# A change to a kernel

A Trainium2 kernel in Tile. Each change is traced through the code before it is run; then its result is given, and at the end why.

## The inputs

From the reference program:

~~~python
D_MODEL = 2048
BATCH = 1
SEQ = 512
DEPTH = 1
HEAD_DIM = 128
N_HEADS = D_MODEL // HEAD_DIM
N_HEADS_A = N_HEADS // 2
N_HEADS_B = N_HEADS - N_HEADS_A
WIDTH_A = N_HEADS_A * HEAD_DIM
WIDTH_B = N_HEADS_B * HEAD_DIM
DIL_CONFIGS = ((128, 1), (512, 4), (2048, 16))
DIL_BLOCK = 128
NSA_KV_GROUPS = 2
NSA_HPG = N_HEADS_B // NSA_KV_GROUPS
KV_WIDTH_B = NSA_KV_GROUPS * HEAD_DIM
CMP_BLOCK = 32
CMP_STRIDE = 16
CMP_HIDDEN = 2 * HEAD_DIM
SEL_BLOCK = 64
SEL_TOP_N = 16
SEL_FORCED_LOCAL = 2
SEL_Q_CHUNK = 64
FORCE_BONUS = 1.0e3
WIN_SIZE = 512
WIN_BLOCK = 128
N_GATES = 3
FFN_HIDDEN = -(-(8 * D_MODEL) // (3 * 256)) * 256
RMS_EPS = 1e-6
NEG_INF = -1e30
COL_SIZES = (WIDTH_A, WIDTH_A, WIDTH_A,
             WIDTH_B,
             KV_WIDTH_B, KV_WIDTH_B,
             KV_WIDTH_B, KV_WIDTH_B,
             KV_WIDTH_B, KV_WIDTH_B,
             N_HEADS_B * N_GATES)
P_IN = sum(COL_SIZES)
kernel_name = "hybrid_dilated_nsa_swiglu_block"
def setup_inputs(seed: int = 0) -> dict:
    key = jax.random.key(seed)
    ks = jax.random.split(key, 20)
    f32 = jnp.float32
    nrm = lambda k, shape, fan_in: jax.random.normal(k, shape, f32) * (fan_in ** -0.5)
    gain = lambda k, shape: 1.0 + 0.02 * jax.random.normal(k, shape, f32)
    return {
        "x": jax.random.normal(ks[0], (BATCH, SEQ, D_MODEL), f32),
        "norm1_g": gain(ks[1], (DEPTH, D_MODEL)),
        "w_in": nrm(ks[2], (DEPTH, D_MODEL, P_IN), D_MODEL),
        "cmp_pe_k": 0.1 * jax.random.normal(ks[3], (DEPTH, CMP_BLOCK, HEAD_DIM), f32),
        "cmp_w1_k": nrm(ks[4], (DEPTH, CMP_BLOCK * HEAD_DIM, CMP_HIDDEN), CMP_BLOCK * HEAD_DIM),
        "cmp_w2_k": nrm(ks[5], (DEPTH, CMP_HIDDEN, HEAD_DIM), CMP_HIDDEN),
        "cmp_pe_v": 0.1 * jax.random.normal(ks[6], (DEPTH, CMP_BLOCK, HEAD_DIM), f32),
        "cmp_w1_v": nrm(ks[7], (DEPTH, CMP_BLOCK * HEAD_DIM, CMP_HIDDEN), CMP_BLOCK * HEAD_DIM),
        "cmp_w2_v": nrm(ks[8], (DEPTH, CMP_HIDDEN, HEAD_DIM), CMP_HIDDEN),
        "grp_norm_a": gain(ks[9], (DEPTH, WIDTH_A)),
        "grp_norm_b": gain(ks[10], (DEPTH, WIDTH_B)),
        "w_out": nrm(ks[11], (DEPTH, WIDTH_A + WIDTH_B, D_MODEL), WIDTH_A + WIDTH_B),
        "norm2_g": gain(ks[12], (DEPTH, D_MODEL)),
        "w_gate": nrm(ks[13], (DEPTH, D_MODEL, FFN_HIDDEN), D_MODEL),
        "w_up": nrm(ks[14], (DEPTH, D_MODEL, FFN_HIDDEN), D_MODEL),
        "w_down": nrm(ks[15], (DEPTH, FFN_HIDDEN, D_MODEL), FFN_HIDDEN),
        "final_g": gain(ks[16], (D_MODEL,)),
    }
def setup_inputs(seed=0):
    import zlib
    import numpy as np
    out = dict(_drawn_inputs(seed))
    spreads = {}
    factors = {'norm1_g': 2.71,
     'cmp_pe_k': 8.0,
     'grp_norm_a': 15.389,
     'grp_norm_b': 15.802,
     'norm2_g': 5.2,
     'final_g': 8.433,
     'cmp_pe_v': 3.109}
    for name, (base, spread) in spreads.items():
        noise = np.random.default_rng([zlib.crc32(name.encode()), seed]).standard_normal(out[name].shape)
        drawn = base * np.exp(spread * noise) if base else spread * noise
        out[name] = __import__('jax').numpy.asarray(drawn.astype(out[name].dtype))
    for name, factor in factors.items():
        out[name] = (out[name] * factor).astype(out[name].dtype)
    return out
~~~

## The kernel

This version passes the check below. Parts that the changes do not touch are left out, as marked.

~~~python
import math
from collections import deque
from contextlib import ExitStack
import numpy as np
import concourse.bass as bass
import concourse.tile as tile
from concourse import mybir
from concourse._compat import with_exitstack
F32 = mybir.dt.float32
F32R = mybir.dt.float32r
AF = mybir.ActivationFunctionType
OP = mybir.AluOpType
S = 512
# ... lines 14 to 16 left out
NH = 8
# ... lines 18 to 36 left out
M = 7
MC = 128 * M
def pair_units(x, y, i):
    return [("pair", x, y, i, n) for n in range(4)]
def plan():
# ... lines 42 to 44 left out
        for half in range(2):
# ... lines 46 to 56 left out
    for half in (1, 0):
        p += [("out", nb, half) for nb in (range(KB) if half else PASS2)]
# ... lines 59 to 63 left out
IN_OFF = {"ks": OFF_KS, "kw": OFF_KW, "vs": OFF_VS, "vw": OFF_VW, "qb": OFF_QB, "qa": OFF_QA,
          "ka": OFF_KA, "va": OFF_VA}
@with_exitstack
def block_kernel(ctx: ExitStack, tc: tile.TileContext, xt, wst, wdn, smalls, wg, w2c, bias, ident_in, out):
# ... lines 68 to 70 left out
    pe, act, dve, pool_e, sp = nc.tensor, nc.scalar, nc.vector, nc.gpsimd, nc.sync
    base = ctx.enter_context(tc.tile_pool(name="base", bufs=1))
    wp = ctx.enter_context(tc.tile_pool(name="wp", bufs=1))
    ps = ctx.enter_context(tc.tile_pool(name="ps", bufs=1, space=bass.MemoryType.PSUM))
    mem = ctx.enter_context(tc.tile_pool(name="mem", bufs=1, space=bass.MemoryType.DRAM))
    kept_o = [mem.tile([128, S], F32, name=f"o{i}") for i in range(KB)]
    kept_hs = [mem.tile([128, S], F32, name=f"res{nb}") for nb in range(KB)]
    kept_acc = mem.tile([128, 2, S], F32, name="squares")
# ... lines 79 to 88 left out
    slot = {x: base.tile([128, KB * S + 64], F32R, name="a" + x) for x in "hl"}
    ah = slot["h"][:, MH:MH + KB * S].rearrange("p (a b) -> p a b", b=S)
    al = slot["l"][:, ML:ML + KB * S].rearrange("p (a b) -> p a b", b=S)
# ... lines 92 to 94 left out
    warm = ps.tile([128, 512], F32, tag="misc", name="warm")
    for _ in range(12):
# ... lines 97 to 100 left out
    RB = 5
    def load_to(n):
        while state["dma"] < min(n, len(units)):
            u = state["dma"]
            t = wp.tile([128, 1024], F32, tag="raw", name="raw", bufs=RB)
            for k in range(2 if u < TWO else 1):
                c = slice(512 * k, 512 * k + 512) if u < TWO else slice(0, 1024)
                sp.dma_start(t[:, c], wst[u][:, c])
# ... lines 109 to 117 stand in the diff
    lag = deque()
    def wsplit(even):
        return both(wp, 512, MH if even else WH, tag="w", name="w", bufs=5)
    class Job:
# ... lines 122 to 124 left out
        def first(self):
# ... lines 126 to 130 left out
            for h, l, src, sign in self.parts():
                act.activation(h, src, AF.Copy, scale=sign)
        def parts(self):
            at = 0
            for src, sign in self.src() if self.pieces else [(self.src(), 1.0)]:
                c = slice(at, at + src.shape[-1])
                at = c.stop
                yield self.h[:, c], self.l[:, c], src, sign
        def second(self):
            for h, l, src, sign in self.parts():
                if sign < 0:
# ... lines 142 to 146 left out
    class Twin:
# ... lines 148 to 153 left out
        def first(self):
# ... lines 155 to 166 left out
    PAIR = ("P1", "P5", "P2", "P6", "X", "P7", "P3", "Y", "P4")
# ... lines 168 to 227 left out
    pos = {"half": 0}
# ... lines 229 to 240 left out
    def later(n, f):
        i = len(lag)
        while i and lag[i - 1][0] > pos["half"] + n:
            i -= 1
        lag.insert(i, (pos["half"] + n, f))
# ... lines 246 to 279 left out
    class Spread:
        def __init__(self, col):
            self.col, self.n = col, col.shape[-1]
        def __call__(self, copy=True, tag="misc", bufs=1, room=False):
            pb = ps.tile([128, 512], F32, tag=tag, name="prb", bufs=bufs)
            for t in range(self.n):
                pe.matmul(pb[:, 128 * t:128 * t + 128], self.col[:, t:t + 1].to_broadcast([128, 128]), ident,
# ... lines 287 to 289 left out
            if not copy:
                return pb
            act.activation(self.r[:, :128 * self.n], pb[:, :128 * self.n], AF.Copy)
# ... lines 293 to 295 left out
    def split_act(i, src, gain, n=0):
# ... lines 297 to 300 left out
        if n:
            later(n, low)
# ... lines 303 to 305 left out
    ap_ = attn.enter_context(tc.tile_pool(name="attn", bufs=1))
    AREAS = {"T2": (32, 0), "T3": (0, 0), "T4": (0, 32)}
    def area(tag, dtype=F32R):
        front, behind = AREAS[tag]
        n = 2 * M * 256
        return ap_.tile([128, front + n + behind], dtype, tag=tag, name=tag)[:, front:front + n]
    early = {n: area(n, d) for n, d in (("T2", F32R), ("T3", F32), ("T4", F32))}
    osb = {}
    gates = ap_.tile([128, 4, 32], F32, name="gates")[:, :, :24]
    kc = sm[:, SM_PK:SM_PK + 64]
    cmp_ = ExitStack()
    cp = cmp_.enter_context(tc.tile_pool(name="cmp", bufs=1))
    kvs = cp.tile([128, 2, 2, 16, 2, 2, 32], F32R, name="kvs")
    wgs = early["T2"][:, :KB * 48].rearrange("p (a i b) -> p a i b", i=2, b=24)
    xsq, wgt = early["T3"][:, :S], early["T3"][:, S:S + KB * 24].rearrange("p (a b) -> p a b", b=24)
    w2 = base.tile([128, S], F32, tag="r", name="w2", bufs=2).rearrange("p (a b) -> p a b", a=4)
    hids = {0: cp.tile([128, 256], F32, name="hids")}
    hidt = {0: cp.tile([128, 2, 1, 64], F32, name="hidt")}
    LO, HI = slice(0, 256), slice(256, 512)
# ... lines 325 to 342 stand in the diff
        if k:
            dve.tensor_tensor(xsq, xsq, t, op=OP.add)
    for k in range(KB):
        x = xc.pop(k)
        split_act(k, x, sm[:, SM_G1 + k:SM_G1 + k + 1])
        later(0 if k < KB - 1 else -1, lambda k=k, x=x: square(k, x))
# ... lines 349 to 354 left out
        run_unit([(pc[n], ah[:, k, :], al[:, k, :], k == 0, k == KB - 1) for n in range(4)])
# ... lines 356 to 358 left out
    split_to(pos["half"] + 4)
    r1 = Rsqrt(tokens(xsq), D)
    pg = ps.tile([128, 512], F32, tag="o", name="pg")
# ... lines 362 to 368 left out
    def kv_low():
        if pend:
            l, u, h = pend.pop()
# ... lines 372 to 378 stand in the diff
        tv = kv_src[0].rearrange("p (i c) -> p i c", i=16)
        c = (SM_PK, SM_PV)[s] + 16 * v
        u = cp.tile([128, S], F32, tag="ku", name="ku", bufs=3)
        uv = u.rearrange("p (i c) -> p i c", i=16)
        n = 32 - v
        if v:
            pool_e.memset(uv[:, :, 31:], 0.0)
# ... lines 386 to 389 left out
        pend.append((l, uv, h))
    kv_src = [None]
    for s in range(2):
        for g in range(2):
            for v in range(2):
                tasks.append(lambda s=s, g=g, v=v: kv_part(s, g, v))
# ... lines 396 to 398 left out
    raw = []
    def mix_load(i):
# ... lines 401 to 404 left out
        if i in (4, 6):
            t = late["pool"].tile([128, 2 * S + 64], F32, tag="qb" if i == 4 else "qa", name="mxy")
            x, y = t[:, :S], t[:, S:2 * S]
        else:
            x, y = (late["pool"].tile([128, S], F32, tag="e3", name="mx") if p is late else
                    ap_.tile([128, S], F32, tag="slots", name="mx") if p is ap_ else
                    cp.tile([128, S], F32, tag="ku", name="mx", bufs=3)
                    for p in ((ap_, late) if i == 5 else (ap_, cp) if i % 2 else (cp, cp)))
        mix_in[i] = x, y
        pool_e.dma_start(x, xt[i])
        pool_e.dma_start(y, xt[M + i])
    def raw_load():
        for n, tag in enumerate(("ka", "va")):
            t = late["pool"].tile([128, 2 * S + 64], F32, tag=tag, name="raw1")[:, :2 * S]
            raw.append(t.rearrange("p (i h c) -> p i h c", h=2, c=256))
            for i in range(2):
                pool_e.dma_start(t[:, S * i:S * i + S], xt[2 * n + i])
# ... lines 422 to 475 left out
            if hooks[0] > 1:
                mixes.popleft()()
# ... lines 478 to 484 stand in the diff
        t = gated[0]
        p = ps.tile([128, 4, 128], F32, tag="misc", name="pgt")
# ... lines 487 to 492 left out
    def w1_unit(n):
        s, i = divmod(n, 8)
        if n == 0:
            hid[0] = ps.tile([128, 512], F32, tag="t", name="phid", bufs=2)
            hid[1] = ps.tile([128, 512], F32, tag="t", name="phid", bufs=2)
        p = hid[s]
        for k in range(2):
            h, l = next_half()
            for a in range(2):
# ... lines 502 to 504 left out
                pe.matmul(p[:, :256], kvs[:, s, v, r, :, :, :], wh, start=(q == 0), stop=False, skip_group_check=True)
                pe.matmul(p[:64, :256], kvs[:, s, v, r, 0, :, :], wl, start=False, stop=(q == 31),
# ... lines 507 to 513 stand in the diff
        for hb in range(2):
            for i in range(2):
                pe.matmul(pt[:, 64 * hb:64 * hb + 64], hids[s][:, 128 * hb:128 * hb + 128],
                          ident[:, 64 * i:64 * i + 64], start=(i == 0), stop=(i == 1))
        if s:
            hidt[1] = late["pool"].tile([128, 384], F32, tag="e1", name="hidt").rearrange(
# ... lines 520 to 530 left out
        p2 = ps.tile([128, 512], F32, tag="misc", name="pcmp")
# ... lines 532 to 545 left out
    def in_unit(p, half, between=0):
        subs = [(p, ah[:, 8 * half + k, :], al[:, 8 * half + k, :], half == 0 and k == 0,
                 half == 1 and k == 7) for k in range(8)]
# ... lines 549 to 552 left out
    def compression(n):
        for _ in range(n):
# ... lines 555 to 558 left out
    def kvq(tag):
        return ap_ if tag[1] in "sw" else late["pool"]
    def pair_unit(x, y, at=None):
        a, b = proj_block(), proj_block()
        dve.memset(b[:, HI], 0.0)
        place_of = {"P1": (a, LO), "P2": (a, LO), "P3": (a, HI),
                    "P6": (b, LO), "P7": (b, LO), "P4": (b, LO), "P5": (b, HI)}
        operand = {"P1": "B11", "P2": "B21", "P3": "B22", "P4": "T4", "P5": "T1", "P6": "T2", "P7": "T3"}
        s = ap_.tile([128, 2, 256], F32, tag="slots", name="slots")
        def add(o, p, q):
            dve.tensor_tensor(o, p, q, op=OP.add)
        for name in PAIR:
# ... lines 571 to 581 left out
            for part in (range(4), range(4, M)):
                h, l = next_half()
                now_in[0] = 1
                for n, k in enumerate(part):
                    w = slice(128 * n, 128 * n + 128)
                    mm(p[:, c], h[:, w], l[:, w], th[:, k, :], tl[:, k, :], name == "P1" and k == 0,
                       name in ("P3", "P4") and k == M - 1)
                if part.stop < M:
                    side_hook[0](1)
            if name == "P1":
# ... lines 592 to 595 left out
            elif name == "P6":
                add(s[:, 0, :], s[:, 1, :], b[:, LO])
            elif name == "P7":
                add(b[:, HI], s[:, 1, :], b[:, LO])
            elif name == "P3":
                add(a[:, HI], a[:, HI], s[:, 0, :])
                x(a)
            elif name == "P4":
                now_in[0] = 0
                y(b)
            if at:
                at(name)
            if name != "P4":
# ... lines 609 to 615 stand in the diff
            dve.scalar_tensor_tensor(t, p, scale, r1, op0=OP.mult, op1=OP.mult)
        if tag == "ks":
            kv["all"] = ap_.tile([128, KALL], F32R, tag="kall", name="kall")
        if tag in ("ks", "kw"):
            h, l = (kv["all"][:, at:at + S] for at in K_AT[tag])
        else:
            h, l = both(kvq(tag), S, MH if tag[0] == "k" else WH, tag=tag, name=tag)
        def parts():
            act.activation(h, t, AF.Copy)
            dve.tensor_tensor(l, t, h.bitcast(F32), op=OP.subtract)
            if tag == "kw":
                fh, fl = (kv["all"][:, at:at + 128] for at in K_FRONT)
                act.activation(fh, t[:, :128], AF.Copy)
                dve.tensor_tensor(fl, t[:, :128], fh.bitcast(F32), op=OP.subtract)
        if side_hook[0] is step:
            cur["after"].append(parts)
# ... lines 632 to 639 stand in the diff
        p = ps.tile([128, 512], F32, tag="misc", name="pv")
        for b in range(4):
            pe.transpose(p[:, 128 * b:128 * b + 128], t[:, 128 * b:128 * b + 128], ident)
        h, l = both(kvq(tag), S, WH, tag=tag, name=tag)
        act.activation(h, p, AF.Copy)
# ... lines 645 to 654 stand in the diff
            self.gate, self.o, self.first, self.last, self.done = gate, o, first, last, done
            self.e = {}
            self.rows = []
            self.begin = now[0] + {"sel": 2, "dil": 3.5}.get(kind, 1.5)
            self.s_steps = ([lambda: self.s([3])] + [lambda t=t: self.joint(t) for t in (2, 1, 0)] if kind == "sel" else
                            [lambda: self.s([3]), lambda: self.s([2]),
                             lambda: self.s([1, 0] if kind == "dil" else [1])])
            self.t_steps = [self.cmp_t, self.cmp_pv] if kind == "cmp" else [
                lambda: self.t([3]), lambda: (self.t([2]), self.t([1, 0])), self.pv]
        def scaled(self, rows, tiles=(), n=0):
# ... lines 665 to 669 left out
            self.rows.append(f)
            later(now_in[0] + n, f)
# ... lines 672 to 679 left out
        def room(self, t):
            n = (512, 384, 384)[3 - t]
            e = late["pool"].tile([128, n], F32, tag=f"e{t}", name="e")
# ... lines 683 to 685 left out
                    self.e[u] = e[:, o:o + 128 * (u + 1)]
                o += 128 * (u + 1)
        def soft(self, todo, then=None):
# ... lines 689 to 698 stand in the diff
                for a, p, t, (m, den) in todo:
                    et = a.e[:, t, :8 * t + 7] if a.kind == "cmp" else a.e[t]
                    act.activation(et, et, AF.Exp, bias=m, scale=-1.0, accum_out=den)
                own = {}
                for a, p, t, (m, den) in todo:
                    if a.kind != "cmp":
                        own.setdefault(a, []).append((t, rows(a, t, den)))
                for a, fs in own.items():
                    a.scaled(lambda fs=fs: [f() for _, f in fs], [t for t, _ in fs])
                if then:
                    then()
            cur["after"].append(exps)
        def stats(self):
            st = late["pool"].tile([128, 4], F32, tag="st", name="st", bufs=4)
            return [(st[:, 2 * c:2 * c + 1], st[:, 2 * c + 1:2 * c + 2]) for c in range(2)]
        def s(self, tiles):
            p = ps.tile([128, 512], F32, tag="sc", name="psc", bufs=2)
# ... lines 716 to 720 left out
            for t, st in zip(tiles, self.stats()):
# ... lines 722 to 724 left out
                todo.append((self, p[:, o:o + 128 * (t + 1)], t, st))
                o += n
            self.soft(todo)
        def joint(self, t):
            p = ps.tile([128, 512], F32, tag="sc", name="psc", bufs=2)
            c, w = self.cmp, self.win
# ... lines 731 to 736 left out
            if t == 2:
                c.e = late["pool"].tile([128, 4, 32], F32, tag="ec", name="ec")
                c.st = late["pool"].tile([128, 8], F32, tag="stc", name="stc", bufs=2)
# ... lines 740 to 743 left out
            if t == 1:
                pe.matmul(p[:, n:n + 32], q[:, 384:], c.k, start=True, stop=True)
                todo.append((c, p[:, n:n + 32], 3, cst[3]))
            if t == 0:
                if "e0" not in late:
                    late["e0"] = late["pool"].tile([128, 128], F32, name="e0")
# ... lines 750 to 843 left out
    def waiting():
        return any(a.kind != "cmp" for _, a in cur["ready"])
    def advance():
        for _ in range(2):
            turn = cur["turn"]
            cur["turn"] ^= 1
            if turn == 0:
                if cur["t"] is None and cur["ready"] and now[0] - cur["ready"][0][0] >= (4 if cur["ready"][0][1].kind == "cmp" else 3):
# ... lines 852 to 855 left out
                if a is not None:
# ... lines 857 to 859 left out
                    if is_pv and (now[0] - cur["tat"] < (2 if a.kind == "cmp" else 2.5) or (a.v is not None and not a.v.ready())):
# ... lines 861 to 870 left out
            else:
# ... lines 872 to 881 left out
                if a is not None:
                    t = cur["t"]
                    if t is not None and t.kind != "cmp" and a.kind != "cmp" and cur["ti"] <= min(cur["si"], 1):
                        continue
                    a.s_steps[cur["si"]]()
                    cur["si"] += 1
# ... lines 888 to 893 stand in the diff
        return False
    def idle():
        return not queue and not cur["after"] and cur["s"] is None and cur["t"] is None and not cur["ready"]
# ... lines 897 to 905 left out
    def head_done(i, grp):
        def f(p):
            if "oh" not in late:
                late["oh"] = base.tile([128, S], F32, tag="r", name="oh", bufs=2)
            osb[i] = o = back(7) if i == 7 else late["oh"]
# ... lines 911 to 917 stand in the diff
                later(0, lambda: dve.tensor_tensor(a, a, t, op=OP.add))
            else:
                how = {} if first_acc[grp] else {"accum_op": OP.add}
# ... lines 921 to 928 stand in the diff
        split_act(i, osb[8 + i], sm[:, SM_GB + i:SM_GB + i + 1], int(2 < i < 7))
    def last_pair(name):
        if name == "P6":
# ... lines 932 to 934 left out
            for i, n in enumerate((2, 3, 4, 5, 6, 6, 7)):
                later(n, lambda i=i: second_group(i))
            rest["own"] = lambda: second_group(7)
        elif name == "P7":
# ... lines 939 to 941 left out
        elif name == "P4":
# ... lines 943 to 945 left out
    def kv_in(name, sign=None):
        def f(p):
            if name[0] == "k":
# ... lines 949 to 958 stand in the diff
            return
        for name in ("ks", "kw", "vs", "vw"):
            p = proj_block()
            for half in range(2):
                if name == "kw" and half:
# ... lines 964 to 970 left out
                in_unit(p, half, W1_AFTER[name][half][0])
                if w1:
                    if name == "ks" and half == 0:
                        gates_out()
                    n = W1_AFTER[name][half][1]
# ... lines 976 to 982 left out
    late["pool"] = attn.enter_context(tc.tile_pool(name="attn2", bufs=1))
    et_h, et_l = (t.rearrange("p (a b) -> p a b", b=128) for t in both(late["pool"], 13 * 128, MH, name="et"))
    late["e3"] = late["pool"].tile([128, 4, 3, 32], F32, name="ecs")
    dve.memset(late["e3"], 0.0)
    dve.memset(et_h[:, 11, :].bitcast(F32), 0.0)
    dve.memset(et_l[:, 11, :].bitcast(F32), 0.0)
    for _ in range(2):
        queue.appendleft(Turn(lambda: next(comp[1], None)))
    side_hook[0] = step
    for j in range(NH):
# ... lines 993 to 1000 stand in the diff
            if j % 4 == 0:
                kh, kl = (kv["all"][:, at + 128:at + 160] for at in K_FRONT)
                act.activation(kh, kc[:, 32 * g:32 * g + 32], AF.Copy)
                dve.tensor_tensor(kl, kc[:, 32 * g:32 * g + 32], kh.bitcast(F32), op=OP.subtract)
            sel = Att("sel", q, kv["ks"], kv["vs"], bb, 3 * j + 1, o, True, False)
            sel.cmp = Att("cmp", q, kc[:, 32 * g:32 * g + 32], V(et_h[:96, 7 + 3 * g, :]), bb, 3 * j, o, False, False)
            sel.win = Att("win", q, kv["kw"], kv["vw"], bb, 3 * j + 2, o, False, True, head_done(8 + j, 1))
# ... lines 1008 to 1010 left out
            queue.append(sel)
            queue.append(sel.win)
        def take_ka(p):
            k = evac(p, "ka")
# ... lines 1015 to 1021 stand in the diff
        if j:
            pair_unit(take_qb, lambda p: took.update(q=evac(p, "qa", -SCALE)))
        else:
# ... lines 1025 to 1030 left out
            for n, f in ((1, lambda: raw_scale(0)), (2, lambda: raw_diff(0)), (2, lambda: mix_step(4, SCALE_X)),
                         (3, lambda: mix_step(4, SUMS)), (3, lambda: raw_scale(1)), (4, lambda: mix_step(4, HIGHS)),
                         (4, lambda: raw_diff(1)), (4, lambda: first_term(0, 2, 0)), (5, lambda: mix_step(4, LOWS)),
                         (5, lambda: mix_step(5, SCALE_X)), (5, lambda: first_term(2, 2, 0)),
                         (5, lambda: first_term(0, 2, 1)), (6, lambda: mix_step(5, SUMS)),
# ... lines 1036 to 1042 stand in the diff
                later(n, f)
            first_q = {x: proj_block() for x in ("qb", "qa")}
            for half in range(2):
                for x in ("qb", "qa"):
# ... lines 1047 to 1052 stand in the diff
    def load_fin(n):
        while len(fin) < min(n, KB // 2):
            k = 2 * len(fin)
            fin.append(wp.tile([128, 1024], F32, tag="raw", name="fin", bufs=RB))
            sp.dma_start(fin[-1].rearrange("p (n c) -> p n c", n=2), wdn[NPH - 1, k:k + 2].rearrange("n p c -> p n c"))
    ORDER0 = ("P1", "P5", "P2", "P7", "P4", "P6", "P3")
    ORDER = ("P1", "P4", "P6", "P5", "P7", "P2", "P3")
    ORDER1 = ("P1", "P4", "P2", "P6", "P5", "P7", "P3")
    def order(f):
        return ORDER0 if not f else ORDER1 if f in (1, 5, 9, 13, 17) or 4 < f <= FB - PH and f % PH in (3, 0) else ORDER
    def quad_jobs(f, names):
# ... lines 1064 to 1068 left out
        def fetch(o, i, k):
            return lambda: pool_e.dma_start(o(), wst[u + i][:, 512 * k:512 * k + 512], accum_op=OP.add)
# ... lines 1071 to 1073 left out
        for k in range(2):
            A11, A21, A22, A12 = (lambda i=i, k=k: q(i, k) for i in range(4))
            if f == 0:
                r["P1", k] = Job(A11, load=None if k else nxt(-1), post=fetch(A11, 1, k))
                r["P5", k] = Job(A21, post=fetch(A21, 0, k))
                r["P7", k] = Job(A11)
                r["P2", k] = Job(A12)
                r["P4", k] = Job(A22, prep=comb(A12, A21))
                r["P6", k] = Job(A21)
                r["P3", k] = Job(A12)
            elif order(f) == ORDER1 and f % PH in (3, 0):
                r["P1", k] = Job(A11)
                r["P4", k] = Job(A22, post=comb(A21, A22))
                r["P6", k] = Job(A22, prep=lambda a=A11, b=A21, o=A22: dve.tensor_tensor(o(), a(), b(), op=OP.add),
                                 post=fetch(A11, 1, k))
                r["P5", k] = Job(A21)
                r["P7", k] = Job(A11)
                r["P2", k] = Job(A12)
                r["P3", k] = Job(A12, prep=comb(A12, A22))
            else:
                r["P1", k] = Job(A11, post=comb(A11, A21))
                r["P4", k] = Job(A22, post=comb(A21, A22))
                r["P6", k] = Job(A22, prep=comb(A22, A11))
                r["P5", k] = Job(A21)
                r["P7", k] = Job(A11)
                r["P2", k] = Job(A12)
                r["P3", k] = Job(A12, prep=comb(A12, A22))
# ... lines 1101 to 1107 left out
        else:
            r["P7", 1].post = lambda: load_fin(RB - 2)
            r["P3", 1].post = lambda: load_fin(RB)
        r["P1", 0].even = f in (0, 2) or f % 2 == 1 or f % PH == 0 and f > 0
# ... lines 1112 to 1119 left out
    DTIME = {"P1": 0, "P2": 3, "P6": 4, "P5": 6, "P7": 8, "P3": 9, "P4": 12}
    second = {}
    def quarter(p, k, name):
# ... lines 1123 to 1132 left out
        return {"P1": (lambda: q(0), None, sums13), "P2": (lambda: q(3), None, None),
                "P6": (lambda: second[k], sum2, None), "P5": (lambda: q(1), None, None),
                "P7": (lambda: q(0), None, None), "P3": (lambda: q(3), sum4, None),
                "P4": (lambda: q(2), None, lambda: load_to(u + RB + 1))}[name]
    def downs(p, items, even=False):
        sched.append(("s", p, items))
        jobs.append(Twin([quarter(p, k, name) for k, name in items], even))
    st = {}
    sched = []
    for f in range(FB):
        qj = quad_jobs(f, order(f))
        p = f // PH - 1
        for i, name in enumerate(order(f)):
            seq = sorted(((k, n) for k in range(8) for n in DTIME), key=lambda x: 7 * x[0] + DTIME[x[1]])
            if name == "P3" and f and f % PH == 0:
                downs(p, seq[:1], True)
            sched.append(("q", f, name))
            jobs += qj[2 * i:2 * i + 2]
            if name == "P3" and f and f % PH == 0:
                for n in range(1, len(seq) - 1, 2):
                    downs(p, seq[n:n + 2], n == 19)
            if name == "P1" and f > PH and f % PH == 1:
                downs(p, seq[-1:])
    for nb in range(KB):
        jobs.append(Job(lambda nb=nb: fin[nb // 2][:, 512 * (nb % 2):512 * (nb % 2) + 512], dst=kept(nb),
# ... lines 1158 to 1164 stand in the diff
    def close_attention():
        side_hook[0] = lambda: None
        def norms():
            r = rest["r"] = Rsqrt(tokens(places[-2]) + tokens(places[-1]), NH * HD)
# ... lines 1169 to 1176 left out
        def close():
# ... lines 1178 to 1185 left out
            for tag in ("ft", "early"):
                for _ in range(2):
                    ffn.tile([128, S], F32, tag=tag, name=tag, bufs=2)
            rest["hsp"] = ExitStack()
            rest["hs"] = rest["hsp"].enter_context(tc.tile_pool(name="hsp", bufs=1)).tile([128, KB, S], F32, name="hs")
            for nb in range(KB):
                sp.dma_start(rest["hs"][:, nb, :], xt[nb])
            for nb, p in pab:
                later(nb // 2, lambda nb=nb, p=p: add_b(nb, p))
        for i in range(8):
            later(i // 2, lambda i=i: split_act(8 + i, osb[i], sm[:, SM_GA + i:SM_GA + i + 1]))
        for n, f in zip(CLOSE, (norms, turn_a, turn_q, close)):
            later(n, f)
# ... lines 1199 to 1204 left out
        dve.tensor_tensor(h, h, rest["a"], op=OP.mult)
        dve.tensor_tensor(p, p, rest["q"], op=OP.mult)
        dve.tensor_tensor(h, h, p, op=OP.add)
# ... lines 1208 to 1214 stand in the diff
        for n in range(2):
            if not s:
                sets.append(next_half())
            if s == 3 and not n:
# ... lines 1219 to 1221 left out
                third = ps.tile([128, 512], F32, tag="sc", name="pab", bufs=2)
                run_unit([(third, ah[:, k, :], al[:, k, :], k == 0, False) for k in range(4)])
            h, l = sets[n]
            mm3(first[n], h[:, 128 * s:128 * s + 128], l[:, 128 * s:128 * s + 128], ah[:, 4 + s, :], al[:, 4 + s, :],
                False, s == 3)
        side_hook[0]()
    pab.extend(enumerate(first))
    for nb in range(2, KB):
# ... lines 1230 to 1234 left out
        else:
            p = out_unit(1, ("proj", "sc", "t")[nb // 2 % 3])
        if "hs" in rest:
            later(0, lambda nb=nb, p=p: add_b(nb, p))
        else:
            pab.append((nb, p))
# ... lines 1241 to 1243 left out
    def ft(name="ft"):
        return ffn.tile([128, S], F32, tag="ft", name=name, bufs=2)
    def early():
        return ffn.tile([128, S], F32, tag="early", name="early", bufs=2)
# ... lines 1248 to 1258 left out
    def terms(nb):
        h, k, n = hs[:, nb, :], hs[:, nb % 8, :], nb % 8
        g, gk = gain2(nb), gain2(nb % 8)
        sq = ps.tile([128, S], F32, tag="sc", name="sq", bufs=2)
        t = ps.tile([128, S], F32, tag="t", name="tm", bufs=2)
# ... lines 1264 to 1301 left out
    for i in range(KB):
        nb = PASS2[i]
        p = out_unit(0)
        later(0, lambda nb=nb, p=p: dve.tensor_tensor(hs[:, nb, :], hs[:, nb, :], p, op=OP.add))
        for i, f in enumerate(terms(nb)):
            later(i + 1, f)
    for n in range(8):
# ... lines 1309 to 1316 stand in the diff
    RESIDUAL = {f: 2 * i for i, f in enumerate((5, 6, 9, 10, 13, 14, 17, 18))}
    def product(f, name):
        key = {"P2": "P1", "P3": "P6" if f else "P3"}.get(name, name)
        if key == name:
            st[key] = banks[name]
# ... lines 1322 to 1334 left out
    def soon(n, f):
        ticks["due"].append((ticks["n"] + n, f))
# ... lines 1337 to 1339 left out
    def down7(p, k, name, wh, wl):
        if not roles:
            seed = ps.tile([128, 512], F32, tag="misc", name="pd")
            pe.matmul(seed[:, :256], ident, sm[:, :1].to_broadcast([128, 256]), start=True, stop=True)
            roles.append((banks["P3"], banks["P4"], seed, ps.tile([128, 512], F32, tag="t", name="pd", bufs=2)))
            roles.append((banks["P1"], banks["P5"], banks["P7"], banks["P6"]))
        b1, b2, b3, b4 = (b[:, :256] for b in roles[k % 2])
        o = {"P1": b1, "P2": b1, "P6": b2, "P3": b2, "P7": b3, "P4": b3, "P5": b4}[name]
        th, tl = parts[name]
        for i in range(2):
            c = slice(128 * i, 128 * i + 128)
            mm(o, wh[:, c], wl[:, c], th[:, i, :], tl[:, i, :], i == 0 and name in ("P1", "P5"), i == 1)
# ... lines 1352 to 1355 left out
        def add(x, q, n):
            how = {"accum_op": OP.add} if p else {}
            return lambda s=sums[x]: pool_e.dma_start(kept_sums[k][:, q:q + n, :], s, **how)
        if name == "P1":
            copy(b2, b1)()
        elif name == "P6":
# ... lines 1362 to 1417 left out
    def finish(f, g, u, c):
# ... lines 1419 to 1424 left out
        if wait:
            later(wait - 1, silu)
# ... lines 1427 to 1439 left out
    held = {}
# ... lines 1441 to 1464 left out
            dve.tensor_tensor(g[:, LO], x("P1"), st["r2"][:, LO], op=OP.mult)
# ... lines 1466 to 1511 left out
    for kind, a, b in sched:
# ... lines 1513 to 1523 left out
        if (f, name) in AWAY:
            first, n, at = AWAY[f, name]
# ... lines 1526 to 1537 left out
        if f and name in ("P1", "P6"):
            o = {"P1": "P6", "P6": "P7"}[name]
            st[o] = banks[o]
            act.activation(st[o][:, :256], st[name][:, :256], AF.Copy)
        if f == 0:
            if name == "P7":
# ... lines 1544 to 1546 left out
                later(1, lambda r=r: st.update(inv=Spread(r.z), r2=Spread(r.y)))
            if name == "P6":
# ... lines 1549 to 1553 left out
                later(5, lambda: act.activation(inv, pinv, AF.Copy))
                st["u"] = early()
            if name in ("P1", "P6", "P3"):
                later(0 if name == "P1" else 1, lambda name=name: after(0, name))
        elif name in ("P1", "P6", "P7", "P2", "P3"):
            later({(FB - 1, "P2"): 0, (FB - 1, "P3"): 3}.get((f, name), 1), lambda f=f, name=name: after(f, name))
    def last():
# ... lines 1561 to 1576 left out
        def square(nb, th):
# ... lines 1578 to 1581 left out
            else:
                t = sqt[:, (LO, HI)[nb % 2]]
                act.activation(t, h, AF.Square)
                if nb < KB - 1:
                    (dve if nb > 12 else pool_e).tensor_tensor(sacc[:, c], sacc[:, c], t, op=OP.add)
            act.activation(h, h, AF.Copy, scale=sm[:, SM_GF + nb:SM_GF + nb + 1])
        r = None
# ... lines 1589 to 1595 stand in the diff
                for i in range(PH):
                    mm3(p[:, :256], wh[:, 128 * i:128 * i + 128], wl[:, 128 * i:128 * i + 128],
                        ah[:, 12 + i, c], al[:, 12 + i, c], i == 0, i == PH - 1)
# ... lines 1599 to 1601 left out
                for _ in range((1, 0, 2)[(2, 4).index(nb) + 1 if th and nb in (2, 4) else 0]):
# ... lines 1603 to 1608 left out
                sq.append((nb, th))
# ... lines 1610 to 1624 left out
def _constants():
# ... lines 1626 to 1631 left out
    bias = np.zeros((16, 128, 512), np.float32)
    for j in range(8):
        sa, sb = slopes[2 * j], slopes[2 * j + 1]
        bias[j] = np.where(mult > 0, sa * r - logm, BIG)
        bias[8 + j] = np.where(r >= 0, sb * r, BIG)
    return ident, bias
def _layout(a):
# ... lines 1639 to 1644 left out
    wst = np.empty((len(units), 128, 1024), np.float32)
# ... lines 1646 to 1670 left out
        wst[i] = b.reshape(128, 1024)
# ... lines 1672 to 1682 left out
    ident, bias = _constants()
    return {"xt": xt, "wst": wst, "wdn": wdn, "smalls": sm, "wg": wg, "w2c": w2, "bias": bias, "ident_in": ident}
_OUT = (2, 128, KB, 256)
def kernel(**inputs):
# ... lines 1687 to 1692 left out
    for name, a in laid.items():
        arrays[f"in_{name}_dram"] = a
        args.append(nc.dram_tensor(f"in_{name}_dram", a.shape, mybir.dt.from_np(a.dtype),
                                   kind="ExternalInput").ap())
    args.append(nc.dram_tensor("out_0_dram", _OUT, F32, kind="ExternalOutput").ap())
# ... lines 1698 to 1703 left out
~~~

## The check

Each version is built for the chip and then run in the instruction-level simulator with its race detector on. The run must end, and the outputs must be finite and agree with the reference within bounds. A version can fail by a data race, a semaphore race, a deadlock, NaN or inf, wrong values, a read of memory that it has not written, or a refusal by the build. The simulator fills memory that was never written with NaN and refuses most reads of bytes that still belong to an earlier tile. Tile gives a tile its slot at its first write; tiles of one tag take their slots in the order in which the code first writes them, while other ready work may be reordered; a deadlock over slots is found when the kernel is built.

## Change 1, to the kernel above

~~~diff
--- before.py
+++ after.py
@@ -109,9 +109,13 @@
             raws[u] = t
             state["dma"] += 1
             if units[u][0] == "pair" and units[u][4] == 0:
-                pool_e.dma_start(t[:, :MC], wst[u + 3][:, :MC], accum_op=OP.add)
+                later(5 if pos["half"] else 0, lambda t=t, u=u: pool_e.dma_start(t[:, :MC], wst[u + 3][:, :MC], accum_op=OP.add))
             if units[u] == ("quad", 0, 1):
                 pool_e.dma_start(t, wst[u + 1], accum_op=OP.add)
+    banked = [0]
+    def proj_block(name="pp"):
+        banked[0] ^= 1
+        return ps.tile([128, 512], F32, tag="pa" if banked[0] else "pb", name=name)
     late = {}
     jobs = []
     todo_b = deque()
@@ -325,18 +329,18 @@
     mixed = {}
     for n, b, c in (("B11", 0, LO), ("T1", 0, HI), ("B21", M, LO), ("B22", M, HI)):
         mixed[n] = tuple(a[:, b:b + M, c] for a in (ah, al))
-    def tmp(name="tmp"):
-        return ap_.tile([128, S], F32, tag="tmp", name=name, bufs=3)
+    def tmp(n, name="tmp"):
+        return ap_.tile([128, S], F32, tag=f"tmp{n}", name=name)
     act.dma_start(sm, smalls)
     xc = {}
     def load_x(k):
-        t = tmp("xc")
+        t = tmp(k % 3, "xc")
         sp.dma_start(t, xt[k])
         xc[k] = t
     load_x(0)
     load_to(1)
     load_x(1)
-    pc = [ps.tile([128, 512], F32, tag=t, name="pc", bufs=2) for t in ("proj", "proj", "sc", "sc")]
+    pc = [proj_block(), proj_block()] + [ps.tile([128, 512], F32, tag="sc", name="pc", bufs=2) for _ in range(2)]
     def square(k, x):
         t = xsq if k == 0 else cp.tile([128, S], F32, tag="ku", name="xsq", bufs=3)
         act.activation(t, x, AF.Square)
@@ -372,7 +376,7 @@
             dve.tensor_tensor(l, u, h.bitcast(F32), op=OP.subtract)
     def kv_part(s, g, v):
         if not v:
-            kv_src[0] = tmp()
+            kv_src[0] = tmp(1 + g)
             dve.tensor_tensor(kv_src[0].rearrange("p (i c) -> p c i", i=16),
                               pc[2 * s + g].rearrange("p (c i) -> p c i", i=16),
                               r1.rearrange("p (c i) -> p c i", i=16), op=OP.mult)
@@ -478,7 +482,7 @@
     side_hook[0] = task
     gated = []
     def gates_in():
-        gated.append(tmp())
+        gated.append(tmp(0))
         dve.tensor_tensor(gated[0][:48, :], pg[:48, :], r1[:48, :], op=OP.mult)
     tasks.insert(2, gates_in)
     def gates_out():
@@ -507,7 +511,7 @@
                           skip_group_check=True)
         if i == 7:
             if s:
-                hids[1] = tmp("hids")[:, :256]
+                hids[1] = tmp(1, "hids")[:, :256]
             act.activation(hids[s], p[:, :256], AF.Copy)
     def compressed(s):
         pt = ps.tile([128, 512], F32, tag="misc", name="phidt")
@@ -609,7 +613,7 @@
                 side_hook[0](0.25 * (M - 4))
     now_in = [0]
     def evac(p, tag, scale=None, keep=False):
-        t = tmp()
+        t = tmp(0 if tag in ("qb", "ks") else 1)
         if scale is None:
             dve.tensor_tensor(t, p, r1, op=OP.mult)
         else:
@@ -632,8 +636,8 @@
         else:
             parts()
         return (h, l, t) if keep else (h, l)
-    def evac_v(p, sign=1.0):
-        t = tmp()
+    def evac_v(p, n, sign=1.0):
+        t = tmp(n)
         dve.scalar_tensor_tensor(t, p, sign, r1, op0=OP.mult, op1=OP.mult)
         return t
     def v_turn(t, tag):
@@ -645,10 +649,11 @@
         dve.tensor_tensor(l, p, h.bitcast(F32), op=OP.subtract)
         return (h, l)
     SCALE = -1.0 / math.sqrt(HD)
+    biases = {}
     def load_bias(i):
-        b = late["pool"].tile([128, 512], F32, tag="bias", name="bias", bufs=2)
+        b = late["pool"].tile([128, 512], F32, tag=f"bias{i // 8}", name="bias")
         sp.dma_start(b, bias[i])
-        return b
+        biases[i] = b
     class Att:
         def __init__(self, kind, q, k, v, bias_t, gate, o, first, last, done=None):
             self.kind, self.q, self.k, self.v, self.bias = kind, q, k, v, bias_t
@@ -689,10 +694,10 @@
             for a, p, t, st in todo:
                 if a.kind == "cmp":
                     n = 8 * t + 7
-                    dve.tensor_tensor_reduce(a.e[:, t, :n], p[:, :n], a.bias[:, 415 - 128 * t:512:16], 1.0, 1e29,
+                    dve.tensor_tensor_reduce(a.e[:, t, :n], p[:, :n], biases[a.bias][:, 415 - 128 * t:512:16], 1.0, 1e29,
                                              OP.add, OP.min, st[0])
                 else:
-                    dve.tensor_tensor_reduce(a.e[t], p, a.bias[:, 384 - 128 * t:512], 1.0, 3e38, OP.add, OP.min, st[0])
+                    dve.tensor_tensor_reduce(a.e[t], p, biases[a.bias][:, 384 - 128 * t:512], 1.0, 3e38, OP.add, OP.min, st[0])
             def rows(a, t, den):
                 return lambda: a.scale_rows(a.e[t], den, t, a.kind == "win")
             def exps():
@@ -888,6 +893,8 @@
                     if cur["si"] == len(a.s_steps):
                         cur["s"] = None
                         cur["ready"].append((now[0], a))
+                        if a.kind in ("win", "dil") and a.bias % 8 < NH - 1:
+                            later(1, lambda: load_bias(a.bias + 1))
                         if a.kind == "sel":
                             cur["ready"].append((now[0], a.cmp))
                     return True
@@ -911,7 +918,7 @@
             act.activation(o, p, AF.Copy)
             if i not in (7, 15):
                 pool_e.dma_start(kept_o[i], o)
-            t = tmp("osq")
+            t = tmp(2, "osq")
             act.activation(t, p, AF.Square)
             a = places.get(late_acc[grp])
             if a is not None:
@@ -921,8 +928,6 @@
                 pool_e.dma_start(kept_acc[:, grp, :], t, **how)
                 first_acc[grp] = False
         return f
-    def proj_block(upto=None):
-        return ps.tile([128, 512], F32, tag="proj", name="pp", bufs=2)
     def second_group(i):
         while 8 + i not in osb:
             step()
@@ -949,10 +954,12 @@
                 kv[name] = evac(p, name, sign)
             else:
                 v = kv[name] = V()
-                t = evac_v(p, sign or 1.0)
+                t = evac_v(p, {"vs": 0, "vw": 2 - kv_at[0]}[name], sign or 1.0)
                 queue.append(Turn(lambda: setattr(v, "x", v_turn(t, name))))
         return f
+    kv_at = [0]
     def kv_group(g, w1):
+        kv_at[0] = g
         if g:
             for x, y in (("ks", "kw"), ("vs", "vw")):
                 pair_unit(kv_in(x), kv_in(y, -1.0))
@@ -993,8 +1000,10 @@
         if j == 4:
             kv_group(1, False)
         g = j // 4
-        bb = load_bias(8 + j)
-        ba = load_bias(j)
+        bb, ba = 8 + j, j
+        if not j:
+            load_bias(bb)
+            load_bias(ba)
         def take_qb(p):
             q = evac(p, "qb", SCALE, True)
             o = {}
@@ -1015,7 +1024,7 @@
             v = took["v"] = V()
             queue.append(Att("dil", took["q"], k, v, ba, None, {}, True, True, head_done(j, 0)))
         def take_va(p):
-            t = evac_v(p, -1.0)
+            t = evac_v(p, 1, -1.0)
             queue.append(Turn(lambda t=t, v=took["v"]: setattr(v, "x", v_turn(t, "va"))))
         took = {}
         end = j == NH - 1
@@ -1036,7 +1045,6 @@
                          (6, lambda: mix_step(6, SCALE_X)), (7, lambda: mix_step(5, HIGHS)),
                          (7, lambda: mix_step(6, SUMS)), (7, lambda: first_term(2, 2, 1)),
                          (8, lambda: mix_step(6, HIGHS)), (8, lambda: mix_step(6, LOWS)),
-                         (8, lambda: took.update(q=evac(first_q["qa"], "qa", SCALE))),
                          (9, lambda: mix_step(5, LOWS)), (9, lambda: first_term(4, 2, 0)),
                          (9, lambda: first_term(6, 1, 0)), (10, lambda: first_term(4, 2, 1)),
                          (10, lambda: first_term(6, 1, 1))):
@@ -1047,6 +1055,7 @@
                     in_unit(first_q[x], half)
                     if half and x == "qb":
                         take_qb(first_q[x])
+            took["q"] = evac(first_q["qa"], "qa", SCALE)
         pair_unit(take_ka, take_va, last_pair if end else None)
     cur["gap"] = 0.5
     fin = []
@@ -1158,7 +1167,7 @@
                         post=(lambda nb=nb: load_fin(nb // 2 + LA + 1)) if nb % 2 else None))
     state["total"] = len(jobs)
     def out_unit(half, tag="proj"):
-        p = ps.tile([128, 512], F32, tag=tag, name="pab", bufs=2)
+        p = proj_block("pab") if tag == "proj" else ps.tile([128, 512], F32, tag=tag, name="pab", bufs=2)
         c = 8 - 8 * half
         run_unit([(p, ah[:, c + k, :], al[:, c + k, :], k == 0, k == 7) for k in range(8)])
         return p
@@ -1208,7 +1217,7 @@
     side_hook[0] = last_steps
     term = {}
     pab = []
-    first = [ps.tile([128, 512], F32, tag="proj", name="pab", bufs=2) for _ in range(2)]
+    first = [proj_block("pab") for _ in range(2)]
     run_unit([(first[n], ah[:, s, :], al[:, s, :], s == 0, False) for n in range(2) for s in range(4)])
     sets = []
     for s in (0, 1, 2, 3):
@@ -1309,8 +1318,8 @@
         later(4 + n, lambda n=n: high("B22", n, hs[:, 8 + n, HI], gain2(8 + n)))
         later(5 + n, lambda n=n: low("B22", n, hs[:, 8 + n, HI], gain2(8 + n)))
     OPERAND = {"P1": "B11", "P2": "B21", "P3": "B22", "P4": "T4", "P5": "T1", "P6": "T2", "P7": "T3"}
-    banks = {n: ps.tile([128, 512], F32, tag=t, name=n, bufs=2)
-             for n, t in (("P1", "proj"), ("P7", "proj"), ("P4", "sc"), ("P6", "sc"), ("P3", "t"))}
+    banks = {n: ps.tile([128, 512], F32, tag=t, name=n, bufs=2) for n, t in (("P4", "sc"), ("P6", "sc"), ("P3", "t"))}
+    banks.update({n: proj_block(n) for n in ("P1", "P7")})
     banks["P5"] = ps.tile([128, 512], F32, tag="o", name="P5")
     SEEDED = ("P6", "P7")
     AWAY = {(1, "P1"): (0, 16, 0)}
@@ -1589,7 +1598,8 @@
         for th in range(2):
             c = (LO, HI)[th]
             for nb in range(KB):
-                p = ps.tile([128, 512], F32, tag=("proj", "sc", "t")[nb % 3], name="pl", bufs=2)
+                p = (ps.tile([128, 512], F32, tag=("sc", "t")[nb % 3 - 1], name="pl", bufs=2) if nb % 3 else
+                     proj_block("pl"))
                 if not th:
                     w[nb] = next_half()
                 wh, wl = w[nb]
~~~

### Trace

1. The hunks, in order.
 - `load_to`: the accumulating DMA into raw tile `t` for a pair's unit 0 moves into `later(5 ...)`. `proj_block` is redefined with tags `pa`/`pb`.
 - `tmp(n)`: tags `tmp0`, `tmp1`, `tmp2`, one slot each, in place of one tag with three. `load_x` uses `k % 3`, and `pc` uses the new banks.
 - `kv_part` takes `tmp(1 + g)`, gates `tmp(0)`, `hids[1]` `tmp(1)`, `evac` 0 or 1, `evac_v` a given n, `osq` 2.
 - `load_bias`: tags `bias0`/`bias1`, one slot each, filling the dict `biases`. `soft` looks tiles up by number, and `advance` loads the next one.
 - `kv_at` picks the tag for `vw`. The first `qa` evacuation leaves the `later` list for a direct call.
 - `out_unit`, `first`, `banks` and `pl` move to `proj_block`.

2. PSUM. The printed tags are `pa`, `pb`, `sc` x2, `t` x2, `misc` and `o`: 2+2+2+1+1 = 8 banks of 2 KiB, the full partition. No printed line keeps tag `proj` after the diff. In `out_unit` the string "proj" is caught by `proj_block("pab") if tag == "proj"`. Hidden lines could hold another use, which cannot be seen.

3. Does strict alternation meet a bank held too long? `banked` flips per call, so calls give pa, pb, pa, pb.
 - `pc` takes one of each, and `ks, kw, vs, vw` alternate. `pair_unit` takes a and b, and its `x(a)` then `y(b)` release them in that order.
 - `first` takes two. The next printed proj pair is nb = 6, 7 (`nb // 2 % 3` is 0), after `add_b(0)` and `add_b(1)` in pab order.
 - P1 and P7 take one each. `pl` takes nb = 0, 3, ..., 15, and `("sc", "t")[nb % 3 - 1]` gives sc for 1 and t for 2, as the old triple did.
 Releases come in the order of requests, so the alternation matches a rotation over two slots.

4. Raw accumulate. Can it be traced after the split that reads `t`? The defaults `t=t, u=u` bind the right tile. `RB` is 5, so unit u needs the slot of u-5.
 - First pair: four `in` units of two halves each (the `first_q` loop) stand between u-5 and u. From the last split of u-5 to the first of u there are about 9 jobs. The DMA comes 5 halves on from the load, leaving about 1.
 - Later pairs: u-1 to u-4 are the previous pair, 7 products of 2 halves plus one half each for X and Y = 16 jobs, leaving about 3.
 The job `prep` and the exact `load_to` calls are left out. Later splits read `t` through tracked dependencies. The Trainium skill (DMA page) requires a semaphore wait between an accumulating DMA and another access of its bytes. Here both writes go to one tile, `sp.dma_start(t...)` then `pool_e.dma_start(t...)`, and that dependency carries the wait.

5. `tmp` at the start. x tiles k = 0..15 go to 0,1,2,...,0, the same rotation as before, so k+3 waits for `square(k)` as before. `kv_part` takes tmp1, tmp2, tmp1, tmp2. Each source is written at v = 0 and used at v = 0 and 1, before the next tile of that tag. `gates_in` is inserted at task 2 and writes tmp0. `gates_out` reads it at `ks` half 0, and `evac(p, "ks")` writes tmp0 only after both halves.

6. `hids[1]` in tmp1. `compressed(1)` allocates from `late["pool"]`, which exists only after `kv_group(0)`, so hids must live past `vs` and `vw`. `vs` writes tmp0, and `vw` writes `2 - kv_at[0]` = 2 at g = 0: three live values in three tags. `kw` also uses tmp1. Whether it is evacuated before hids is written rests on `W1_AFTER`, which is left out. The passing order is most likely kw first.

7. `qb` of j = 0 writes tmp0 while the `vs` turn may be pending. The queue front is two compression turns, then `vs`, then `vw`. `step` runs from the first half, and `take_qb` comes after 6 halves. So the `vs` turn is most likely traced first; a late turn would make the DVE write wait for its transposes.

8. The steady pairs, in halves from the start of a head.
 - `qb` at 13 (tmp0), `qa` at 16 (tmp1), `ka` at 29 (tmp1), `va` at 32 (tmp1), next `qb` at 45, next `qa` at 48.
 - The kept fp32 `qb`, read by `joint` through `q[:, 384:]`, now lives 32 halves. The old rotation gave it 16, until `va`.
 - `ka` to `va` is 3 halves, and `ka`'s `parts` sit in `cur["after"]`, run by the next steps.
 - `va` to next `qa` is 16 halves instead of 26. Its `Turn` stands behind `dil` j only and reads nothing from head j+1. A late turn would delay the write.
 - `kv_group(1)`: ks 0, kw 1, vs 0, vw 1, then qb 0 and qa 1, with the same spacing.
 `osq` alone holds tmp2 there, written and read in sequence.

9. Bias. Which `a` does `lambda: load_bias(a.bias + 1)` see? `a` is a local of this `advance` call, and `return True` follows in the same branch with no reassignment, so the cell keeps that unit.
 - First: j = 0 loads 8 and 0. `sel` and its `joint` steps read 8 for sel, cmp and part of win, then `win` reads the rest. Only after win's last `s` step is 9 requested, so no later reader wants 8.
 - Middle: between `win` 3 and `sel` 4 stand the three score steps of `dil` 3, against `later(1)`, so `biases[12]` exists. `dil` 3 to `dil` 4 is separated by 4 + 3 steps.
 - Last: `a.bias % 8 < NH - 1` stops at 15 and 7.
 `exps` does not read the bias. The sync-queue DMA waits for DVE reads already traced. Two `[128, 512]` tiles replace two, so there is no growth.

10. The last head. `second_group` may call `step()` in a loop without advancing halves, which would freeze a pending `load_bias`. It starts at P6 of the last pair. `win` 6 and `dil` 6 were queued about a pair or more earlier, so loads 15 and 7 should already be made.

11. First `qa`. The old entry ran 8 halves on, and the `first_q` loop holds exactly 8 halves. The direct call sits at the same place, before `pair_unit` asks for its banks and before `take_ka` reads `took["q"]`. The write to tmp1 follows the compression turns that read hids.

12. Weighing. The riskiest new access is the single-slot `tmp1` shared by hids, qa, ka and va. The `vw` choice `2 - kv_at[0]` and the queue order close it as far as printed. Second is the late accumulate, closed by the distance RB = 5 gives. No certain fault was found, and hidden `W1_AFTER`, `load_to` and `tmp` callers leave some doubt. The forecast is that the version passes.

Verdict before the run: it passes the check (chance of passing: 80 in 100).

### Result

The version passed the check. It also gave the right result on a Trainium2 chip.

## Why change 1 passed

A near version deadlocked:

~~~text
DeadlockException: Deadlock detected!
Tile raw_1642 (needed by I-1643, InstDMACopy from kernel.py::108) is waiting for a slot of tag 'raw' (without tag= or offset=, a tile's tag is its name) of pool 'wp' (bufs=5); all of that tag's slots are held by raw_1289, raw_1358, raw_1399, raw_1448, raw_1640.
Tile pp_1495 (needed by I-1496, InstMemset from kernel.py::567) is waiting for a slot of tag 'pb' of pool 'ps' (bufs=1); all of that tag's slots are held by pp_1288.
If the tiles on a line above must be live at the same time, raise bufs= for their tag or give some of them another tag.
  line 1708, in kernel: with tile.TileContext(nc) as tc:
~~~

From that version to this one:

~~~diff
--- before.py
+++ after.py
@@ -1046,5 +1046,4 @@
                          (7, lambda: mix_step(6, SUMS)), (7, lambda: first_term(2, 2, 1)),
                          (8, lambda: mix_step(6, HIGHS)), (8, lambda: mix_step(6, LOWS)),
-                         (8, lambda: took.update(q=evac(first_q["qa"], "qa", SCALE))),
                          (9, lambda: mix_step(5, LOWS)), (9, lambda: first_term(4, 2, 0)),
                          (9, lambda: first_term(6, 1, 0)), (10, lambda: first_term(4, 2, 1)),
@@ -1057,4 +1056,5 @@
                     if half and x == "qb":
                         take_qb(first_q[x])
+            took["q"] = evac(first_q["qa"], "qa", SCALE)
         pair_unit(take_ka, take_va, last_pair if end else None)
     cur["gap"] = 0.5
~~~

The tightest place is the start of the first `pair_unit(take_ka, take_va, ...)`. `proj_block` alternates `pa` and `pb`, one slot each. In `first_q`, `qb` takes `pa` and `qa` takes `pb`. Then `a, b = proj_block(), proj_block()` pins `b` to `pb`, and `dve.memset(b[:, HI], 0.0)` is its first write, before any `next_half()` of the pair.

The direct `took["q"] = evac(first_q["qa"], "qa", SCALE)` is traced before that memset, so the reader of `pb` comes first.

The near version left this evacuation in the `later` list. Its message has `pp_1495`, needed by an `InstMemset`, waiting for `pb` held by `pp_1288`. That is `b` waiting for the `qa` block, so its evacuation evidently came after the memset. The message does not name the instruction that closes the circle. Likely the evacuation stood behind the blocked memset, and the wait for `raw` followed.

The kernel before the change had the deferred entry too. There both blocks shared tag `proj` with `bufs=2`, and a slot goes out at first write. The memset let `b` take the slot freed by `qb`, and `a` took the one of `qa` at its first matmul, after `next_half()`. The deciding rule is slot at first write, as stated with the check, applied to these lines.

The trace in hindsight. The forecast was right. Step 11 was nearest: it noted that the direct call comes before `pair_unit` asks for banks. Its "The direct call sits at the same place" is false: the count of 8 halves is right, but the near run shows the deferred evacuation came after the memset. Step 3 is false in "the alternation matches a rotation over two slots": in the first pair `b` is written before `a`, so the rotation gave `b` the slot of `qb`, while alternation gives it that of `qa`. Step 8 is false in its figures for the old rotation, 16 halves for `qb` and 26 for `va`: by its own positions a rotation over three slots gives 19 and 29, and that count too leaves out the `osq` tiles, which `head_done` also took from the one tag `tmp` before the change, so once heads finish a slot came round after fewer evacuations. Step 6 guessed the order of `kw` and `hids[1]`, and step 4 rested on left-out `prep` and `load_to` calls. The pass settles that neither stops this version in the simulator.

To carry over. When a tag with two slots is split into two tags with one slot each, compare the order of first writes, early memsets included, with the order of the tile() calls. Check that the last reader of each old tile is traced before the first write that now needs exactly its slot.
